# A change to a kernel

A Trainium2 kernel in Tile. Each change is traced through the code before it is run; then its result is given, and at the end why.

## The inputs

From the reference program:

~~~python
D_MODEL = 1024
BATCH = 1
SEQ = 512
DEPTH = 2
GRID_W = 64
CTX_LEN = 256
D_MIX = D_MODEL
D_RWKV = D_MIX // 4
RWKV_HEAD_DIM = 64
RWKV_HEADS = D_RWKV // RWKV_HEAD_DIM
DECAY_LORA = 64
ICL_LORA = 64
D_CONV = D_MIX // 4
CONV_WIDTH = 3
D_ATTN = D_MIX // 2
DIFF_HEAD_DIM = 64
DIFF_V_DIM = 2 * DIFF_HEAD_DIM
DIFF_HEADS = D_ATTN // DIFF_V_DIM
Q_BLOCK = 128
ROPE_THETA = 10000.0
ROPE_AXIS_DIM = DIFF_HEAD_DIM // 2
NORM_EPS = 1e-6
RWKV_GN_EPS = 64e-5
IN_SPLITS = (D_RWKV, D_RWKV, D_RWKV, DECAY_LORA, DECAY_LORA, ICL_LORA, ICL_LORA, D_RWKV,
             D_CONV, D_CONV, D_CONV, D_CONV,
             D_ATTN, D_ATTN, D_ATTN, D_ATTN)
D_IN = 4 * D_RWKV + 2 * DECAY_LORA + 2 * ICL_LORA + 4 * D_CONV + 4 * D_ATTN
CHUNK = 64
N_LEFT_CHUNKS = 8
BAND = (N_LEFT_CHUNKS + 1) * CHUNK
HEAD_DIM = 64
N_HEADS_A = 8
N_HEADS_B = 8
A_W = N_HEADS_A * HEAD_DIM
B_W = N_HEADS_B * HEAD_DIM
MIX_W = A_W + B_W
REL_CLIP = 256
LRU_WIDTH = D_MODEL
LRU_BLOCKS = 4
CONV_WIDTH_2 = 4
def setup_inputs(seed=0):
    out = dict(first_inputs(seed))
    for name, value in second_inputs(seed + 1).items():
        if name != "x":
            out[name + "_2"] = value
    return out
def setup_inputs(seed=0):
    import zlib
    import numpy as np
    out = dict(_drawn_inputs(seed))
    spreads = {}
    factors = {'rwkv_w_up': 5.761,
     'rwkv_ln_g': 3.906,
     'rwkv_ln_b': 30.235,
     'diff_subln_g': 2.734,
     'rg_b_a_2': 58.555,
     'rg_b_i_2': 27.394}
    for name, (base, spread) in spreads.items():
        noise = np.random.default_rng([zlib.crc32(name.encode()), seed]).standard_normal(out[name].shape)
        drawn = base * np.exp(spread * noise) if base else spread * noise
        out[name] = __import__('jax').numpy.asarray(drawn.astype(out[name].dtype))
    for name, factor in factors.items():
        out[name] = (out[name] * factor).astype(out[name].dtype)
    return out
~~~

## The kernel

This version passes the check below. Parts that the changes do not touch are left out, as marked.

~~~python
import math
from contextlib import ExitStack
import numpy as np
import concourse.bass as bass
import concourse.tile as tile
from concourse import mybir
F32 = mybir.dt.float32
F32R = mybir.dt.float32r
I32 = mybir.dt.int32
AF = mybir.ActivationFunctionType
ALU = mybir.AluOpType
AX = mybir.AxisListType
PSUM = bass.MemoryType.PSUM
DRAM = bass.MemoryType.DRAM
P = 128
D = 1024
KC = 8
TL = 512
TC = 256
WP = (1,1,0,1,0,1)
T = TL + TC
DEPTH = 2
DFF = 2816
NF = DFF // P
EPS = 1e-6
HALVES = (slice(0, 256), slice(256, 512))
GN_EPS = 64e-5
# ... lines 28 to 30 left out
class Pack:
    def __init__(self):
        self.parts, self.off, self.n = [], {}, 0
    def add(self, name, arr):
        arr = np.ascontiguousarray(np.asarray(arr, np.float32))
        assert arr.shape[0] == P and arr.ndim == 2, (name, arr.shape)
        self.off[name] = (self.n, arr.shape[1])
        self.parts.append(arr)
        self.n += arr.shape[1]
    def array(self):
        return np.ascontiguousarray(np.concatenate(self.parts, axis=1))
def rope_tables():
    rows = TL // 64
    row = np.repeat(np.arange(rows, dtype=np.float32), 64)
    col = np.tile(np.arange(64, dtype=np.float32), rows)
    inv = (10000.0 ** (-np.arange(0, 32, 2, dtype=np.float32) / np.float32(32))).astype(np.float32)
    cos = np.zeros((P, TL), np.float32)
    sin = np.zeros((P, TL), np.float32)
# ... lines 49 to 52 left out
        ang = (pos * inv[e % 16]).astype(np.float32)
        cos[p] = np.cos(ang)
        sin[p] = np.sin(ang) * (-1.0 if e < 16 else 1.0)
    return cos, sin
def const_pack0():
    k = Pack()
    k.add("ident", np.eye(P))
    k.add("ones", np.ones((P, P)))
    return k
def const_pack():
    k = Pack()
    i = np.arange(P)
    same = (i[:, None] // 64) == (i[None, :] // 64)
    k.add("bd", same)
    k.add("hd", (i[:, None] // 64) == np.arange(2)[None, :])
    k.add("cen", np.eye(P) - same / 64.0)
    s = (i % 64)[:, None]
    t = np.arange(64)[None, :]
    for d in (0, 1):
        lt = (s < t) if d == 0 else (s > t)
        le = (s <= t) if d == 0 else (s >= t)
        db = (s // 16) == (t // 16)
        k.add(f"ms{d}", lt)
        k.add(f"mi{d}", le)
        k.add(f"mo{d}", lt & ~db)
    sel = np.zeros((P, 2))
    sel[[0, 2], 0] = 1
    sel[[1, 3], 1] = 1
    k.add("sel4", sel)
    k.add("db", ((i % 64) // 16)[:, None] == np.arange(4)[None, :])
    tt = np.arange(512)
    k.add("rs0", np.broadcast_to((tt % 64 != 0).astype(np.float32), (P, 512)))
    even = (i < 64).astype(np.float32)[:, None]
    k.add("even", even)
    k.add("odd", 1.0 - even)
    cos, sin = rope_tables()
    k.add("cos", cos)
    k.add("sin", sin)
    return k
def param_pack(a):
    k = Pack()
    for l in range(DEPTH):
        for n in ("norm_pre_g", "norm_post_g"):
            k.add(f"{n}{l}", _cols(a[n][l]).T)
        k.add(f"mod_b{l}", _cols(a["mod_b"][l]).T)
        for n in ("rwkv_w0", "rwkv_a0"):
            k.add(f"{n}{l}", _cols(a[n][l]).reshape(4, P).T)
        for n in ("rwkv_k_k", "rwkv_k_a", "rwkv_ln_g", "rwkv_ln_b"):
            k.add(f"{n}{l}", _cols(a[n][l]).T)
        k.add(f"rwkv_r_k{l}", np.asarray(a["rwkv_r_k"][l]).reshape(2, P).T)
        k.add(f"conv_w{l}", _cols(a["conv_w"][l]).reshape(6, P).T)
        k.add(f"subln{l}", np.asarray(a["diff_subln_g"][l]).reshape(P, 1))
        k.add(f"dlam{l}", np.concatenate([np.asarray(a["diff_lambda"][l]).T, np.zeros((64, 4), np.float32)], 0))
        for n in ("norm_mix_pre_2", "norm_mix_post_2", "norm_ffn_pre_2", "norm_ffn_post_2"):
            k.add(f"{n}{l}", _cols(a[n][l]).T)
    k.add("rg_conv_w", _cols(np.asarray(a["rg_conv_w_2"])[0, :, 0, :]).reshape(32, P).T)
    for n in ("rg_conv_b_2", "rg_lambda_2"):
        k.add(n, _cols(a[n][0]).T)
    for n in ("rg_b_a_2", "rg_b_i_2"):
        k.add(n, np.asarray(a[n][0]).reshape(8, P).T)
    return k
def _wt(w, nk=8):
    K, N = w.shape
    return np.ascontiguousarray(w.reshape(K // (P * nk), nk, P, N // P, P).transpose(3, 0, 2, 1, 4))
# ... lines 117 to 124 stand in the diff
    o["wout"] = np.stack([_wt(a["w_out"][l])[:, 0] for l in range(2)])
    o["wup"] = np.ascontiguousarray(np.stack([a["rwkv_w_up"].reshape(2, P, 256), a["rwkv_a_up"].reshape(2, P, 256)], 2))
    o["wv"] = np.ascontiguousarray(a["w_in"][:, :, 26 * P:30 * P].reshape(2, 2, 4, P, 2, 256).transpose(0, 4, 1, 3, 2, 5))
    aw = a["attn_w_in_2"][0]
    o["win2"] = _wt(np.concatenate([aw[:, 0:1024], aw[:, 1536:2560]], 1))[:, 0]
    vw = np.concatenate([aw[:, 1024:1536], aw[:, 2560:3072]], 1)
    o["wv2"] = np.ascontiguousarray(vw.reshape(2, 4, P, 4, 256).transpose(3, 0, 2, 1, 4))
    rb = np.pad(a["attn_rel_bias_2"][0], ((0, 0), (127, 127)), mode="edge")
    pi_, mi_ = np.arange(P)[:, None], np.arange(512)[None, :]
    o["bias2"] = np.ascontiguousarray(rb[:, np.minimum(pi_ - mi_ + 384, 383) + 383])
# ... lines 135 to 137 left out
    o["rgg"] = np.ascontiguousarray(g.reshape(4, 2, 2, P, 256).transpose(0, 3, 1, 2, 4))
    o["rgout"] = _wt(a["rg_w_out_2"][0])[:, 0]
    o["fg"] = np.stack([_wt(a["ffn_w_gate_2"][l])[:, 0] for l in range(2)])
    o["fu"] = np.stack([_wt(a["ffn_w_up_2"][l])[:, 0] for l in range(2)])
    o["fd"] = np.stack([np.ascontiguousarray(a["ffn_w_down_2"][l].reshape(NF, P, KC, P).transpose(2, 1, 0, 3)) for l in range(2)])
    o["params"] = param_pack(a).array()
    o["consts"] = const_pack().array()
    o["consts0"] = const_pack0().array()
    return o
POFF = None
def _offsets():
    z = lambda *s: np.zeros(s, np.float32)
    dummy = dict(norm_pre_g=z(2, D), norm_post_g=z(2, D), mod_b=z(2, 3 * D), rwkv_w0=z(2, 2, 256), rwkv_a0=z(2, 2, 256),
                 rwkv_k_k=z(2, 256), rwkv_k_a=z(2, 256), rwkv_ln_g=z(2, 256), rwkv_ln_b=z(2, 256), rwkv_r_k=z(2, 4, 64),
                 conv_w=z(2, 3, 256), diff_subln_g=z(2, P), diff_lambda=z(2, 4, 64), norm_mix_pre_2=z(2, D),
                 norm_mix_post_2=z(2, D), norm_ffn_pre_2=z(2, D), norm_ffn_post_2=z(2, D), rg_conv_w_2=z(1, 4, 1, D),
                 rg_conv_b_2=z(1, D), rg_lambda_2=z(1, D), rg_b_a_2=z(1, 4, 256), rg_b_i_2=z(1, 4, 256))
    return param_pack(dummy).off, const_pack().off, const_pack0().off
class Kern:
    def __init__(self, es, tc, ins, out, dbg=None, upto=99):
        self.es, self.tc, self.nc = es, tc, tc.nc
        self.i, self.out, self.dbg_aps, self.upto = ins, out, dbg or {}, upto
        self.poff, self.coff, self.c0off = _offsets()
        self.uid = 0
        self.rb = 1
        self.cb = 2
        self.ntmp = 3
        self.nst = 5
        self.nax = 2
        self.wpool = False
    def dbg(self, name, ap):
        if name in self.dbg_aps:
            self.nc.sync.dma_start(out=self.dbg_aps[name], in_=ap)
    def pool(self, name, side=None, space=None, es=None):
        self.uid += 1
        kw = dict(name=f"{name}{self.uid}", bufs=1, reuse_waits="tile")
        if side is not None:
            kw["side"] = side
        if space is not None:
            kw["space"] = space
        return (es or self.es).enter_context(self.tc.tile_pool(**kw))
    def t(self, pool, shape, tag, bufs=1, dt=F32):
        self.uid += 1
        return pool.tile(list(shape), dt, tag=tag, name=f"{tag}_{self.uid}", bufs=bufs)
    def setup(self):
        nc = self.nc
        self.cp = self.pool("const")
        n = sum(w for _, w in self.poff.values())
        self.par = self.t(self.cp, [P, n], "par")
        n = sum(w for _, w in self.c0off.values())
# ... lines 188 to 195 stand in the diff
    def c(self, name):
        if name in self.c0off:
            o, w = self.c0off[name]
            return self.con0[:, o:o + w]
        o, w = self.coff[name]
        return self.con[:, o:o + w]
    def load_w(self, src, nk=8, ncol=P, keep=None):
        nc = self.nc
        raw = self.t(self.wp, [P, nk, ncol], "wraw", self.wb[0])
        nc.sync.dma_start(out=raw, in_=src)
        pool, n = keep or (self.wp, self.wb[1])
        hi = self.t(pool, [P, nk, ncol], "whi", n, F32R)
        lo = self.t(pool, [P, nk, ncol], "wlo", n, F32R)
        nc.scalar.copy(out=hi, in_=raw)
        (nc.gpsimd if self.wpool else nc.vector).tensor_tensor(out=lo, in0=raw, in1=hi.bitcast(F32), op=ALU.subtract)
        return hi, lo
    def split(self, hi, lo, src):
        self.nc.scalar.copy(out=hi, in_=src)
        self.nc.vector.tensor_tensor(out=lo, in0=src, in1=hi.bitcast(F32), op=ALU.subtract)
    def gemm(self, ps, wl, mov, total=None):
        nc = self.nc
        tot = sum(nk for _, _, nk in wl)
        kc = 0
        for hi, lo, nk in wl:
            for k in range(nk):
                for (w, sel) in ((hi, 0), (hi, 1), (lo, 0)):
                    for pp, mv in zip(ps, mov):
                        nc.tensor.matmul(pp, lhsT=w[:, k, :], rhs=mv(kc)[sel], start=(kc == 0 and w is hi and sel == 0),
                                         stop=(kc == tot - 1 and w is lo))
                kc += 1
    def rsqrt_cols(self, pool, src, n, eps=None, floor=None):
        nc = self.nc
        T_ = lambda s, dt=F32: self.t(pool, [P, 24], "rq" + s, 2, dt)[:, 0:n]
        v, m, y = T_("v"), T_("m"), T_("y")
        if eps is not None:
            nc.vector.tensor_scalar(out=v, in0=src, scalar1=float(eps), scalar2=None, op0=ALU.add)
        else:
            nc.vector.tensor_scalar(out=v, in0=src, scalar1=float(floor), scalar2=None, op0=ALU.max)
        nc.vector.tensor_scalar(out=m.bitcast(I32), in0=v.bitcast(I32), scalar1=1, scalar2=None, op0=ALU.logical_shift_right)
        nc.vector.tensor_scalar(out=y.bitcast(I32), in0=m.bitcast(I32), scalar1=-1.0, scalar2=float(0x5F3759DF), op0=ALU.mult, op1=ALU.add)
        for _ in range(3):
            nc.vector.tensor_tensor(out=m, in0=y, in1=y, op=ALU.mult)
            nc.vector.scalar_tensor_tensor(out=m, in0=m, scalar=-0.5, in1=v, op0=ALU.mult, op1=ALU.mult)
            nc.vector.scalar_tensor_tensor(out=y, in0=m, scalar=1.5, in1=y, op0=ALU.add, op1=ALU.mult)
        return y
    def tok_sum(self, ps, sqs, n):
        nc = self.nc
# ... lines 243 to 248 stand in the diff
            dg = self.t(pool, [P, P], "dg", 2)
            nc.vector.tensor_scalar(out=dg, in0=self.c("ident"), scalar1=cols[:, b:b + 1], scalar2=None, op0=ALU.mult)
            nc.tensor.matmul(ps[:, b * P:b * P + P], lhsT=self.c("ones"), rhs=dg, start=True, stop=True)
    def heads_bcast(self, pool, ps, cols):
        nc = self.nc
        dg = self.t(pool, [P, 2, 64], "dg", 2)
        nc.vector.tensor_copy(out=dg, in_=cols.unsqueeze(2).broadcast_to([P, 2, 64]))
        nc.tensor.transpose(ps, dg.rearrange("p a b -> p (a b)"), self.c("ident"))
    def rw_alloc(self, l, es):
        nc = self.nc
        rp = self.rp = self.pool("rw", es=es)
        R = self.R = {}
        for n in ("r", "v", "m0", "m1", "ks0", "ks1", "ys0", "ys1"):
            R[n] = self.dp.tile([P, 2, T], F32, tag=f"rw{n}_{l}", name=f"rw{n}_{l}", bufs=1)
# ... lines 263 to 268 left out
        nc.vector.tensor_scalar(out=q[:, 0:4], in0=self.pc(f"rwkv_w0{l}", 0, 4), scalar1=0.5, scalar2=None, op0=ALU.mult)
# ... lines 270 to 296 left out
    def rw_keys(self, l, ks, st):
        nc, R, rp = self.nc, self.R, self.rp
        q = R["coef"]
        pt = self.t(self.pa, [P, 512], "ax", self.nax)
        for hp in range(2):
            sq = self.t(st, [P, T], "st", self.nst)
# ... lines 303 to 306 left out
        for hp in range(2):
            mm = [self.t(st, [P, T], "st", self.nst) for _ in range(2)]
# ... lines 309 to 325 left out
        ps = self.t(self.pa, [P, 8, 64], "ax", self.nax)
# ... lines 327 to 334 left out
        nc.scalar.copy(out=vt, in_=ps)
        return vt
    def rw_stage(self, l, d, st, with_y):
# ... lines 338 to 342 left out
        par = R["n"] % self.rb
# ... lines 344 to 348 left out
        for j, src in ((0, "lw"), (1, "la")):
            ps = self.t(pa, [P, 512], "ax", self.nax)
            th = tmp()
            for hp in range(2):
                nc.tensor.matmul(ps[:, hp * 256:hp * 256 + 256], lhsT=R["wup"][dh, j, hp * 128:hp * 128 + 128], rhs=R[src][dh, sl],
                                 start=True, stop=True)
                nc.scalar.activation(th[:, hp * 256:hp * 256 + 256], ps[:, hp * 256:hp * 256 + 256], AF.Tanh, scale=0.5,
                                     bias=q[:, 4 * j + 2 * d + hp:4 * j + 2 * d + hp + 1])
# ... lines 357 to 365 left out
        if d == 0:
            pc, pv, edge, last = pp[:, :, 1:65], pp[:, :, 0:64], pp[:, :, 0:1], pp[:, :, 64:65]
        else:
            pc, pv, edge, last = pp[:, :, 0:64], pp[:, :, 1:65], pp[:, :, 64:65], pp[:, :, 0:1]
        nc.gpsimd.memset(edge, 1.0)
        nc.scalar.activation(pc, cu, AF.Exp)
        nc.scalar.activation(pi, cu, AF.Exp, scale=-1.0)
        plast = self.t(rp, [P, 8], "plast", 3)
        nc.vector.tensor_copy(out=plast, in_=last.rearrange("p a b -> p (a b)"))
        G = self.t(rp, [P, 8, 2, 64], "G", self.rb)
# ... lines 376 to 434 left out
        nc.scalar.copy(out=X[:, 1, :, :], in_=X[:, 0, :, :].rearrange("p i j -> p j i"))
# ... lines 436 to 445 left out
        ps = self.t(pa, [P, 8, 64], "tx", 1)
# ... lines 447 to 512 left out
    def rw_readout(self, l, tb, zsrc, pool, ax, put):
# ... lines 514 to 523 left out
        ps = ax()
        nc.tensor.matmul(ps, lhsT=self.c("cen"), rhs=yc, start=True, stop=True)
        nc.scalar.copy(out=yc, in_=ps)
        nc.scalar.activation(y1, ps, AF.Square, scale=0.125)
        pt = ax()
# ... lines 529 to 532 left out
        rs = self.rsqrt_cols(self.cp, pt[:, 0:8], 8, eps=GN_EPS)
        ps = ax()
# ... lines 535 to 546 left out
        ps = ax()
        nc.tensor.matmul(ps, lhsT=self.c("bd"), rhs=bp, start=True, stop=True)
# ... lines 549 to 556 left out
    def mod_setup(self):
        nc = self.nc
        sc = self.t(self.cp, [P, KC, 2], "silc")
        nc.scalar.activation(sc, self.cct, AF.Tanh, scale=0.5)
        nc.vector.scalar_tensor_tensor(out=sc.rearrange("p a b -> p (a b)"), in0=sc.rearrange("p a b -> p (a b)"), scalar=1.0,
                                       in1=self.cct.rearrange("p a b -> p (a b)"), op0=ALU.add, op1=ALU.mult)
        nc.vector.tensor_scalar(out=sc, in0=sc, scalar1=0.5, scalar2=None, op0=ALU.mult)
        self.c4 = self.t(self.cp, [P, KC, 4], "c4", 1, F32R)
        nc.scalar.copy(out=self.c4[:, :, 0:2], in_=sc)
        nc.vector.tensor_tensor(out=self.c4[:, :, 2:4], in0=sc, in1=self.c4[:, :, 0:2].bitcast(F32), op=ALU.subtract)
        self.mod = [self.t(self.cp, [P, 24, 2], f"mod{l}") for l in range(2)]
    def mod_block(self, l, nb):
        nc = self.nc
        ps = self.t(self.pm, [P, 512], "mm", self.nmm)
        for pcx in range(4):
            hi, lo = self.load_w(self.i["modw"][l, nb, :, pcx * 2:pcx * 2 + 2, :], nk=2, ncol=512)
            for k in range(2):
                kc = pcx * 2 + k
                nc.tensor.matmul(ps[0:4, :], lhsT=self.c4[:, kc, :], rhs=hi[:, k, :], start=kc == 0, stop=False)
                nc.tensor.matmul(ps[0:4, :], lhsT=self.c4[:, kc, :], rhs=lo[:, k, :], start=False, stop=kc == 7)
        row = self.t(self.wp, [4, 512], "wraw", self.wb[0])
        nc.scalar.copy(out=row, in_=ps[0:4, :])
        pt = self.t(self.pm, [P, 4, 2], "mm", self.nmm)
        for c in range(4):
# ... lines 581 to 612 stand in the diff
        ps, mv = [], []
        out = [None, None]
        for g, (on, s) in enumerate(((lat, slice(0, 512)), (ctx, slice(512, 768)))):
            if on:
                t = self.t(self.pm, [P, 512], "mm", self.nmm)[:, 0:s.stop - s.start]
                out[g] = t
                ps.append(t)
                mv.append(lambda kc, s=s: (hi[:, kc, s], lo[:, kc, s]))
        self.gemm(ps, [(wh, wl, 8)], mv)
        return out
    def silu2(self, dst, ps, pool):
        nc = self.nc
        n = ps.shape[-1]
        th = self.t(pool, [P, 512], "sth", 1)[:, 0:n]
        nc.scalar.activation(th, ps, AF.Tanh, scale=0.5)
        nc.vector.scalar_tensor_tensor(out=dst, in0=th, scalar=1.0, in1=ps, op0=ALU.add, op1=ALU.mult)
    def layer(self, l):
        nc, tc = self.nc, self.tc
        self.wpool = WP[0]
        last = l == DEPTH - 1
        W = self.i["win"][l]
        dt = lambda nm, n=T: self.dp.tile([P, n], F32, tag=f"{nm}_{l}", name=f"{nm}_{l}", bufs=1)
# ... lines 635 to 639 left out
                D_[f"{n}{h}"] = dt(f"{n}{h}")
        for b in range(6):
            D_[f"v{b}"] = dt(f"v{b}", 512)
        self.D_ = D_
        ctxo = not last
        with ExitStack() as es:
# ... lines 646 to 672 stand in the diff
            self.rw_alloc(l, es)
            R = self.R
            def rput(dst, ps):
                if ps[0] is not None:
                    nc.scalar.copy(out=dst[:, 256:768], in_=ps[0])
                if ps[1] is not None:
                    nc.vector.tensor_copy(out=dst[:, 0:256], in_=ps[1])
# ... lines 680 to 683 left out
            self.rw_keys(l, ks, st)
# ... lines 685 to 688 left out
            for n, base, cx in (("r", 0, ctxo), ("v", 4, True)):
                for hp in range(2):
                    s = ST()
                    rput(s, self.proj(W[base + hp], ctx=cx))
# ... lines 693 to 731 left out
            for h in range(4):
# ... lines 733 to 747 left out
                ps = self.proj(W[30 + h], ctx=ctxo)
                s = ST()
                self.silu2(s[:, 0:512], ps[0], st)
                n = 512
                if ctxo:
                    self.silu2(s[:, 512:768], ps[1], st)
                    n = T
                nc.sync.dma_start(out=D_[f"z{h}"][:, 0:n], in_=s[:, 0:n])
            hi, lo = self.h
            for half in range(2):
                pcs = [self.load_w(self.i["wv"][l, half, p_], nk=4, ncol=256) for p_ in range(2)]
                for b in range(6):
                    ps = self.t(self.pm, [P, 512], "mm", self.nmm)[:, 0:256]
                    tk = slice(b * 128, b * 128 + 128)
                    for kc in range(8):
                        wh, wl = pcs[kc // 4]
                        k = kc % 4
                        nc.tensor.matmul(ps, lhsT=hi[:, kc, tk], rhs=wh[:, k, :], start=kc == 0, stop=False)
                        nc.tensor.matmul(ps, lhsT=hi[:, kc, tk], rhs=wl[:, k, :], start=False, stop=False)
                        nc.tensor.matmul(ps, lhsT=lo[:, kc, tk], rhs=wh[:, k, :], start=False, stop=kc == 7)
# ... lines 768 to 773 stand in the diff
            self.attn_phase(l, es)
            if self.upto < l + 0.4:
                return
            self.outproj_phase(l, es)
    def attn_phase(self, l, es):
        nc = self.nc
        self.wpool = WP[1]
        last = l == DEPTH - 1
# ... lines 782 to 784 left out
        self.yh = [(self.t(yp, [P, T], f"yhi{c}", 1, F32R), self.t(yp, [P, T], f"ylo{c}", 1, F32R)) for c in range(8)]
        n = TL if last else T
        with ExitStack() as e2:
            p2 = self.pool("ps2", space=PSUM, es=e2)
            pa = self.pool("paa", space=PSUM, es=e2)
            self.pm, self.nmm = pa, 1
            ap = self.pool("at", es=e2)
            AXT = lambda: self.t(pa, [P, 512], "ax", 2)
# ... lines 793 to 796 left out
            nc.tensor.matmul(pl[:, 0:2], lhsT=self.c("ones"), rhs=pr, start=True, stop=True)
# ... lines 798 to 811 left out
            for h in range(4):
# ... lines 813 to 831 left out
                for qp in range(2 if last else 3):
                    k0 = 0 if qp < 2 else 512
                    nk = T - k0
                    nb = nk // 128
# ... lines 836 to 855 left out
                    for qi in range(2):
# ... lines 857 to 864 left out
                        for b0 in range(0, nb, 4):
                            b1 = min(nb, b0 + 4)
                            pt = AXT()
# ... lines 868 to 887 left out
                cols = self.rsqrt_cols(self.cp, v_, n // P, eps=EPS)
                nc.vector.tensor_tensor(out=cols, in0=cols, in1=r_, op=ALU.mult)
                nc.vector.tensor_tensor(out=osb[:, 0:n], in0=osb[:, 0:n], in1=z[:, 0:n], op=ALU.mult)
                for a in range(0, n, 512):
                    b = min(n, a + 512)
                    bc = AXT()
# ... lines 894 to 901 left out
    def post_gemm(self, pieces, mov, grp, x, y, gain, nh, np_, keep=None, after=None):
        nc = self.nc
        n = x.shape[-1]
        acc = self.t(np_, [P, n], "acc")
        wide = [slice(0, 512)] + ([slice(512, n)] if n > 512 else [])
        def put(m, s, p_):
            nc.vector.tensor_copy(out=y[:, m, s], in_=p_)
            if m == 0:
                nc.scalar.activation(acc[:, s], p_, AF.Square, scale=1.0 / 32)
            else:
                for a in range(s.start, s.stop, 256):
                    sq = self.t(np_, [P, 256], "sq8", 4)
                    nc.scalar.activation(sq, p_[:, a - s.start:a - s.start + 256], AF.Square, scale=1.0 / 32)
                    nc.gpsimd.tensor_tensor(out=acc[:, a:a + 256], in0=acc[:, a:a + 256], in1=sq, op=ALU.add)
        for m in range(KC - nh):
            wl = [self.load_w(ap, nk=nk) + (nk,) for ap, nk in pieces(m)]
            ps = [self.t(self.pm, [P, 512], "mm", self.nmm)[:, 0:s.stop - s.start] for s in wide]
            self.gemm(ps, wl, [lambda kc, s=s: mov(kc, s) for s in wide])
            for s, p_ in zip(wide, ps):
                put(m, s, p_)
        wls = [[self.load_w(ap, nk=nk, keep=keep) + (nk,) for ap, nk in pieces(m)] for m in range(KC - nh, KC)]
        for s, g in grp:
            for m in range(KC - nh, KC):
                ps = self.t(self.pm, [P, 512], "mm", self.nmm)[:, 0:s.stop - s.start]
                self.gemm([ps], wls[m - KC + nh], [lambda kc: mov(kc, s)])
                with self.tc.high_priority():
                    put(m, s, ps)
            with self.tc.high_priority():
                nb = (s.stop - s.start) // P
                pt = self.t(self.pm, [P, 512], *self.nt)
                self.tok_sum(pt, [acc[:, s]], nb * P)
                cols = self.rsqrt_cols(self.cp, pt[:, 0:nb], nb, eps=EPS)
                bc = self.t(self.pm, [P, 512], *self.nt)[:, 0:nb * P]
                self.bcast(np_, bc, cols, nb)
                for m in range(KC):
                    nc.vector.scalar_tensor_tensor(out=y[:, m, s], in0=y[:, m, s], scalar=gain(m, g), in1=bc, op0=ALU.mult, op1=ALU.mult)
                    nc.vector.tensor_tensor(out=x[:, m, s], in0=x[:, m, s], in1=y[:, m, s], op=ALU.add)
                    if after is not None:
                        after(m, s)
            yield s, g
    def sq_stats(self, x, s, np_):
        nc = self.nc
        n = s.stop - s.start
        acc = self.t(np_, [P, n], "acc2", 1)
        for kc in range(KC):
            sq = acc if kc == 0 else self.t(np_, [P, 256], "sq8", 4)[:, 0:n]
            nc.scalar.activation(sq, x[:, kc, s], AF.Square, scale=1.0 / 32)
            if kc:
                nc.gpsimd.tensor_tensor(out=acc, in0=acc, in1=sq, op=ALU.add)
        pt = self.t(self.pm, [P, 512], *self.nt)
        self.tok_sum(pt, [acc], n)
        return self.rsqrt_cols(self.cp, pt[:, 0:n // P], n // P, eps=EPS)
    def outproj_phase(self, l, es):
        nc = self.nc
# ... lines 956 to 980 stand in the diff
        g = self.pc(f"{gname}{l}", kc)
        nc.scalar.activation(hi[:, kc, s], self.x[:, kc, s], AF.Copy, scale=g)
        nc.vector.scalar_tensor_tensor(out=lo[:, kc, s], in0=self.x[:, kc, s], scalar=g, in1=hi[:, kc, s].bitcast(F32), op0=ALU.mult, op1=ALU.subtract)
    def prenorm_stats(self, s):
        nc = self.nc
        b = s.start // P
        cols = self.sq_stats(self.x, s, self.np_)
        nc.vector.tensor_copy(out=self.rsc[:, b:b + 2], in_=cols)
        bc = self.t(self.pm, [P, 512], *self.nt)[:, 0:256]
        self.bcast(self.np_, bc, cols, 2)
        nc.scalar.copy(out=self.rsb[:, s], in_=bc)
    def new_h(self):
        self.h = (self.t(self.hp_, [P, KC, TL], "hhi", 1, F32R), self.t(self.hp_, [P, KC, TL], "hlo", 1, F32R))
        self.rsb = self.t(self.np_, [P, TL], "rsb", 1)
# ... lines 995 to 997 left out
    def proj2m(self, ws, halves=True, ps=None):
        hi, lo = self.h
        wl = [self.load_w(w) for w in ws]
        ps = ps or [self.t(self.pm, [P, 512], "mm", self.nmm) for _ in ws]
# ... lines 1002 to 1021 left out
        self.wp, self.wb = self.pool("wts2", es=es), (2, 3)
        self.np_ = self.pool("nrm", es=es)
        self.hp_ = self.pool("h2", es=es)
    def attn2(self):
        nc = self.nc
        self.wpool = WP[3]
        with ExitStack() as es:
            yp = self.pool("y2", es=es)
            yh = [(self.t(yp, [P, TL], f"yhi{c}", 1, F32R), self.t(yp, [P, TL], f"ylo{c}", 1, F32R)) for c in range(8)]
            with ExitStack() as e2:
                pa = self.pm = self.pool("pa2", space=PSUM, es=e2)
                self.nmm, self.nt = 2, ("ax", 6)
                AXT = lambda: self.t(pa, [P, 512], "ax", 6)
# ... lines 1035 to 1040 left out
                hi, lo = self.h
                tri = self.t(ap, [P, 128], "tri", 1, F32R)
                m8 = self.t(ap, [P, 128], "m8", 1, F32R)
                nc.vector.tensor_scalar(out=m8, in0=self.c("ones"), scalar1=-8.0, scalar2=None, op0=ALU.mult)
# ... lines 1045 to 1048 left out
                def values(part, g):
                    vhi = self.t(ap, [P, 4, 256], "vhi", 2, F32R)
                    vlo = self.t(ap, [P, 4, 256], "vlo", 2, F32R)
                    pcs = [self.load_w(self.i["wv2"][part * 2 + g, p_], nk=4, ncol=256) for p_ in range(2)]
                    for b in range(4):
                        if b == 2:
                            yield vhi, vlo
                        ps = self.t(self.pm, [P, 512], "mm", self.nmm)[:, 0:256]
                        tk = slice(b * 128, b * 128 + 128)
                        for kc in range(8):
                            wh, wl = pcs[kc // 4]
                            k = kc % 4
                            nc.tensor.matmul(ps, lhsT=hi[:, kc, tk], rhs=wh[:, k, :], start=kc == 0, stop=False)
                            nc.tensor.matmul(ps, lhsT=hi[:, kc, tk], rhs=wl[:, k, :], start=False, stop=False)
                            nc.tensor.matmul(ps, lhsT=lo[:, kc, tk], rhs=wh[:, k, :], start=False, stop=kc == 7)
                        rc = self.rsc[:, b:b + 1]
                        nc.scalar.activation(vhi[:, b, :], ps, AF.Copy, scale=rc)
                        nc.vector.scalar_tensor_tensor(out=vlo[:, b, :], in0=ps, scalar=rc, in1=vhi[:, b, :].bitcast(F32),
                                                       op0=ALU.mult, op1=ALU.subtract)
                    yield vhi, vlo
# ... lines 1069 to 1118 left out
    def chunk_attn(self, ap, AXT, qk, hp, vhi, vlo, c64):
# ... lines 1120 to 1131 left out
        for qb in range(4):
# ... lines 1133 to 1150 left out
            for e in range(2):
                pt = AXT()
# ... lines 1153 to 1163 left out
    def stick_front(self, ap, AXT, qk, e):
# ... lines 1165 to 1171 left out
        for kb in (3, 2, 1, 0):
# ... lines 1173 to 1175 left out
            for i, (x, y) in enumerate(((kh, qh), (kh, ql), (kl, qh))):
                mm = nc.tensor.matmul(zp, lhsT=x[h, kb * 128:kb * 128 + 128], rhs=y[h, q], start=i == 0 and kb != 1, stop=i == 2,
                                      skip_group_check=kb in (1, 3))
                if i == 0 and kb == 3:
                    first = mm
                if i == 0 and kb == 1:
                    self.tc.add_manual_dep(mm.ins, first.ins.name, mybir.DependencyInfo(mybir.DependencyClass.NoSync, mybir.DependencyReason.DATA),
                                           reason="start flag")
# ... lines 1184 to 1194 left out
    def stick_back(self, ap, AXT, front, vhi, vlo, c64, tri, m8):
# ... lines 1196 to 1198 left out
        for kb in (3, 2, 1, 0):
# ... lines 1200 to 1202 left out
            for w, k2 in lst:
                for src in (nh, nl):
                    nc.tensor.matmul(zp[:, (k2 - kb) * 128:n], lhsT=w, rhs=src[:, self.OFF[k2]:self.OFF[k2 + 1]], start=False, stop=True,
                                     skip_group_check=True)
# ... lines 1207 to 1214 left out
        self.wpool = WP[4]
# ... lines 1216 to 1232 left out
    def rglru(self):
        nc = self.nc
        self.wpool = WP[5]
        with ExitStack() as es:
            yp = self.pool("y3", es=es)
            yh = [(self.t(yp, [P, TL], f"yhi{c}", 1, F32R), self.t(yp, [P, TL], f"ylo{c}", 1, F32R)) for c in range(8)]
            with ExitStack() as e2:
# ... lines 1240 to 1256 left out
                for blk in range(4):
# ... lines 1258 to 1274 left out
                    for j in range(2):
# ... lines 1276 to 1308 left out
                        nc.scalar.activation(g, gn, AF.Square)
                        nc.vector.tensor_scalar(out=g, in0=g, scalar1=0.044715, scalar2=1.0, op0=ALU.mult, op1=ALU.add)
                        nc.gpsimd.tensor_tensor(out=g, in0=g, in1=gn, op=ALU.mult)
                        nc.scalar.activation(g, g, AF.Tanh, scale=math.sqrt(2.0 / math.pi))
                        nc.vector.scalar_tensor_tensor(out=g, in0=g, scalar=1.0, in1=gn, op0=ALU.add, op1=ALU.mult)
                        nc.vector.scalar_tensor_tensor(out=g, in0=g, scalar=0.5, in1=hs, op0=ALU.mult, op1=ALU.mult)
                        self.split(yh[c][0], yh[c][1], g)
            self.gemm_out(lambda m: [(self.i["rgout"][m], 8)], lambda kc, s: (yh[kc][0][:, s], yh[kc][1][:, s]), "norm_mix_post_2", 1, 3, ("norm_ffn_pre_2", 1))
def build(tc, aps, out, dbg=None, upto=99):
    with ExitStack() as es:
        K = Kern(es, tc, aps, out, dbg, upto)
# ... lines 1320 to 1326 stand in the diff
            if upto >= 1:
                K.layer(1)
        if upto >= 2:
            with ExitStack() as e2:
                K.second_setup(e2)
                K.attn2()
                if upto >= 3:
                    K.ffn(0)
                if upto >= 4:
                    K.rglru()
                if upto >= 5:
                    K.ffn(1)
# ... lines 1339 to 1344 stand in the diff
    arrays = {f"in_{k}_dram": v for k, v in prep(inputs).items()}
    nc = bacc.Bacc("TRN2", target_bir_lowering=False, num_devices=1)
    aps = {k[3:-5]: nc.dram_tensor(k, v.shape, mybir.dt.from_np(v.dtype), kind="ExternalInput").ap() for k, v in arrays.items()}
    out = nc.dram_tensor("out_0_dram", (P, KC, TL), F32, kind="ExternalOutput").ap()
    with tile.TileContext(nc) as tc:
# ... lines 1350 to 1352 left out
    return np.ascontiguousarray(y.transpose(1, 0, 2).reshape(D, TL).T)[None]
~~~

## The check

Each version is built for the chip and then run in the instruction-level simulator with its race detector on. The run must end, and the outputs must be finite and agree with the reference within bounds. A version can fail by a data race, a semaphore race, a deadlock, NaN or inf, wrong values, a read of memory that it has not written, or a refusal by the build. The simulator fills memory that was never written with NaN and refuses most reads of bytes that still belong to an earlier tile. Tile gives a tile its slot at its first write; tiles of one tag take their slots in the order in which the code first writes them, while other ready work may be reordered; a deadlock over slots is found when the kernel is built.

## Change 1, to the kernel above

~~~diff
--- before.py
+++ after.py
@@ -117,8 +117,7 @@
 def prep(inputs):
     a = {k: np.asarray(v) for k, v in inputs.items()}
     o = {}
-    o["xT"] = np.ascontiguousarray(a["x"][0].T.reshape(KC, P, TL).transpose(1, 0, 2))
-    o["ctxT"] = np.ascontiguousarray(a["ctx"][0].T.reshape(KC, P, TC).transpose(1, 0, 2))
+    o["xT"] = np.ascontiguousarray(np.concatenate([a["x"][0], a["ctx"][0]], 0).T.reshape(KC, P, T).transpose(1, 0, 2))
     o["cc"] = np.ascontiguousarray(np.stack([a["c"][0], a["c_ctx"]], -1).reshape(KC, P, 2).transpose(1, 0, 2))
     o["modw"] = np.ascontiguousarray(a["mod_w"].reshape(2, KC, P, 6, 512).transpose(0, 3, 2, 1, 4))
     o["win"] = np.stack([_wt(a["w_in"][l])[:, 0] for l in range(2)])
@@ -188,8 +187,6 @@
         self.con0 = self.t(self.cp, [P, n], "con0")
         self.cct = self.t(self.cp, [P, KC, 2], "cct")
         nc.sync.dma_start(out=self.cct, in_=self.i["cc"])
-        nc.sync.dma_start(out=self.par, in_=self.i["params"])
-        nc.sync.dma_start(out=self.con0, in_=self.i["consts0"])
     def pc(self, name, j=0, n=1):
         o, w = self.poff[name]
         return self.par[:, o + j:o + j + n]
@@ -243,6 +240,16 @@
         for b in range(n // P):
             for i, sq in enumerate(sqs):
                 nc.tensor.matmul(ps[:, b:b + 1], lhsT=sq[:, b * P:b * P + P], rhs=self.c("ones")[:, 0:1], start=i == 0, stop=i == len(sqs) - 1)
+    def tok_sum2(self, st, sq, i):
+        ps = st[0]
+        for b in range(sq.shape[-1] // P):
+            mm = self.nc.tensor.matmul(ps[:, b:b + 1], lhsT=sq[:, b * P:b * P + P], rhs=self.c("ones")[:, 0:1], start=i == 0 and b == 0,
+                                       stop=i == KC - 1, skip_group_check=True)
+            if i == 0 and b == 0:
+                st["first"] = mm
+            elif i == 0:
+                self.tc.add_manual_dep(mm.ins, st["first"].ins.name, mybir.DependencyInfo(mybir.DependencyClass.NoSync, mybir.DependencyReason.DATA),
+                                       reason="start flag")
     def bcast(self, pool, ps, cols, nb):
         nc = self.nc
         for b in range(nb):
@@ -581,32 +588,58 @@
             nc.tensor.matmul(pt[:, c, :], lhsT=row[:, c * 128:c * 128 + 128], rhs=self.c("sel4")[0:4, :], start=True, stop=True)
         nc.vector.tensor_tensor(out=self.mod[l][:, nb * 4:nb * 4 + 4, :], in0=pt,
                                 in1=self.pc(f"mod_b{l}", nb * 4, 4).unsqueeze(2).broadcast_to([P, 4, 2]), op=ALU.add)
-    def prenorm_mod(self, l, x, hp_):
-        nc = self.nc
-        hi = self.t(hp_, [P, KC, T], "hhi", 1, F32R)
-        lo = self.t(hp_, [P, KC, T], "hlo", 1, F32R)
-        grp = ((slice(0, 512), 0), (slice(512, 768), 1))
-        tp = self.pool("pn", es=self.pes)
+    def new_hm(self, side_es):
+        hp_ = self.pool("h", side="right", es=side_es)
+        self.h = (self.t(hp_, [P, KC, T], "hhi", 1, F32R), self.t(hp_, [P, KC, T], "hlo", 1, F32R))
+    def mod_gain(self, l, pool):
+        G = self.G = self.t(pool, [P, KC, 2], "G1")
+        for i in range(2):
+            k = slice(4 * i, 4 * i + 4)
+            self.nc.vector.scalar_tensor_tensor(out=G[:, k], in0=self.mod[l][:, 8 + 4 * i:12 + 4 * i, :], scalar=1.0,
+                                                in1=self.pc(f"norm_pre_g{l}", 4 * i, 4).unsqueeze(2).broadcast_to([P, 4, 2]), op0=ALU.add, op1=ALU.mult)
+    def mod_chunk(self, l, kc, s, g, t):
+        nc = self.nc
+        hi, lo = self.h
+        nc.scalar.activation(t, t, AF.Identity, scale=self.G[:, kc, g:g + 1], bias=self.mod[l][:, kc, g:g + 1])
+        nc.scalar.copy(out=hi[:, kc, s], in_=t)
+        (nc.gpsimd if kc % 2 else nc.vector).tensor_tensor(out=lo[:, kc, s], in0=t, in1=hi[:, kc, s].bitcast(F32), op=ALU.subtract)
+    def first_norm(self, es):
+        nc = self.nc
+        xp = self.pool("x0", es=es)
+        x = self.t(xp, [P, KC, T], "x0")
+        for kc in range(KC):
+            nc.sync.dma_start(out=x[:, kc, :], in_=self.i["xT"][:, kc, :])
+            if kc == 0:
+                nc.sync.dma_start(out=self.con0, in_=self.i["consts0"])
+                nc.sync.dma_start(out=self.par, in_=self.i["params"])
+        acc = self.t(xp, [P, T], "acc")
+        for kc in range(KC):
+            sq = acc if kc == 0 else self.t(xp, [P, T], "sq", 2)
+            nc.scalar.activation(sq, x[:, kc, :], AF.Square, scale=1.0 / 32)
+            if kc:
+                nc.gpsimd.tensor_tensor(out=acc, in0=acc, in1=sq, op=ALU.add)
         pt = self.t(self.pm, [P, 512], "mm", self.nmm)
-        sq = self.t(tp, [P, KC, T], "sq")
+        self.tok_sum(pt, [acc], T)
+        cols = self.rsqrt_cols(self.cp, pt[:, 0:6], 6, eps=EPS)
+        rb = self.t(xp, [P, T], "rb")
+        for a, b in ((0, 512), (512, 768)):
+            bc = self.t(self.pm, [P, 512], "mm", self.nmm)[:, 0:b - a]
+            self.bcast(xp, bc, cols[:, a // P:b // P], (b - a) // P)
+            nc.scalar.copy(out=rb[:, a:b], in_=bc)
         for kc in range(KC):
-            nc.scalar.activation(sq[:, kc, :], x[:, kc, :], AF.Square, scale=1.0 / 32)
-        self.tok_sum(pt, [sq[:, kc, :] for kc in range(KC)], T)
-        cols = self.rsqrt_cols(self.cp, pt[:, 0:6], 6, eps=EPS)
-        rs = [self.t(self.pm, [P, 512], "mm", self.nmm)[:, 0:s.stop - s.start] for s, g in grp]
-        for s, g in grp:
-            self.bcast(tp, rs[g], cols[:, s.start // P:s.stop // P], (s.stop - s.start) // P)
-        G = self.t(tp, [P, KC, 2], "G1")
-        nc.vector.tensor_scalar(out=G, in0=self.mod[l][:, 8:16, :], scalar1=1.0, scalar2=None, op0=ALU.add)
-        nc.vector.tensor_tensor(out=G, in0=G, in1=self.pc(f"norm_pre_g{l}", 0, 8).unsqueeze(2).broadcast_to([P, KC, 2]), op=ALU.mult)
+            (nc.gpsimd if kc % 2 else nc.vector).tensor_tensor(out=x[:, kc, :], in0=x[:, kc, :], in1=rb, op=ALU.mult)
+        self.mod_setup()
+        wp, wb = self.wp, self.wb
+        self.wp, self.wb = self.pool("wm", es=es), (6, 3)
+        for i in range(2):
+            for nb in (i, 2 + i):
+                self.mod_block(0, nb)
+        self.wp, self.wb = wp, wb
+        self.mod_gain(0, xp)
         for kc in range(KC):
-            h = self.t(tp, [P, T], "h32", 3)
-            for s, g in grp:
-                nc.vector.tensor_tensor(out=h[:, s], in0=x[:, kc, s], in1=rs[g], op=ALU.mult)
-                nc.vector.tensor_scalar(out=h[:, s], in0=h[:, s], scalar1=G[:, kc, g:g + 1], scalar2=self.mod[l][:, kc, g:g + 1],
-                                        op0=ALU.mult, op1=ALU.add)
-            self.split(hi[:, kc, :], lo[:, kc, :], h)
-        return hi, lo
+            for s, g in ((slice(0, 512), 0), (slice(512, 768), 1)):
+                self.mod_chunk(0, kc, s, g, x[:, kc, s])
+        nc.sync.dma_start(out=self.con, in_=self.i["consts"])
     def proj(self, w, lat=True, ctx=True):
         hi, lo = self.h
         wh, wl = self.load_w(w)
@@ -646,27 +679,14 @@
             self.pm = self.pool("pm", space=PSUM, es=es)
             self.pa = self.pool("pa", space=PSUM, es=es)
             self.nmm = 3
-            hpool = self.pool("h", es=es)
-            with ExitStack() as pes:
-                self.pes = pes
-                if l == 0:
-                    xp = self.pool("x0", es=pes)
-                    x = self.t(xp, [P, KC, T], "x0")
-                    for kc in range(KC):
-                        nc.sync.dma_start(out=x[:, kc, 0:512], in_=self.i["xT"][:, kc, :])
-                        nc.sync.dma_start(out=x[:, kc, 512:768], in_=self.i["ctxT"][:, kc, :])
-                    nc.sync.dma_start(out=self.con, in_=self.i["consts"])
-                    self.mod_setup()
-                    for nb in range(4):
-                        self.mod_block(0, nb)
-                else:
-                    x = self.x
-                self.h = self.prenorm_mod(l, x, hpool)
             if l == 0:
-                self.dbg("h0", self.h[0].bitcast(F32))
+                self.hes = ExitStack()
+                self.new_hm(self.hes)
+                with ExitStack() as pes:
+                    self.wpool = False
+                    self.first_norm(pes)
+                    self.wpool = WP[0]
             else:
-                self.xs = self.dp.tile([P, KC, TL], F32, tag="xs", name="xs", bufs=1)
-                nc.sync.dma_start(out=self.xs, in_=self.x[:, :, 0:512])
                 self.xes.close()
             st = self.pool("st", es=es)
             ST = lambda: self.t(st, [P, T], "st", self.nst)
@@ -768,6 +788,7 @@
                     s = self.t(st, [P, 512], "sz", 1)
                     nc.scalar.copy(out=s[:, 0:256], in_=ps)
                     nc.sync.dma_start(out=D_[f"v{b}"][:, half * 256:half * 256 + 256], in_=s[:, 0:256])
+        self.hes.close()
         if self.upto < l + 0.2:
             return
         with ExitStack() as es:
@@ -956,25 +977,51 @@
         self.wpool = WP[2]
         last = l == DEPTH - 1
         n = TL if last else T
+        if not last:
+            self.hes = ExitStack()
+            self.new_hm(self.hes)
         self.xes = ExitStack()
         xpool = self.pool("x", side="right", es=self.xes)
         self.x = x = self.t(xpool, [P, KC, n], "x")
         if l == 0:
-            nc.sync.dma_start(out=x[:, :, 0:512], in_=self.i["xT"])
-            nc.sync.dma_start(out=x[:, :, 512:768], in_=self.i["ctxT"])
+            nc.sync.dma_start(out=x, in_=self.i["xT"])
         else:
             nc.sync.dma_start(out=x[:, :, 0:512], in_=self.xs)
         with ExitStack() as e2:
             self.pm = self.pool("pmo", space=PSUM, es=e2)
-            self.nmm, self.nt = 4, ("nt", 1)
+            self.nmm, self.nt = 5, ("nt", 3)
             op = self.pool("op", es=e2)
             gg = self.t(op, [P, KC, 2], "gg")
             nc.vector.tensor_tensor(out=gg, in0=self.mod[l][:, 16:24, :], in1=self.pc(f"norm_post_g{l}", 0, 8).unsqueeze(2).broadcast_to([P, KC, 2]), op=ALU.mult)
             y = self.t(op, [P, KC, n], "y")
             grp = [(slice(0, 256), 0), (slice(256, 512), 0)] + ([] if last else [(slice(512, 768), 1)])
-            for _ in self.post_gemm(lambda m: [(self.i["wout"][l, m], 8)], lambda kc, s: (self.yh[kc][0][:, s], self.yh[kc][1][:, s]),
-                                    grp, x, y, lambda m, g: gg[:, m, g:g + 1], 2, op):
-                pass
+            after = None
+            if not last:
+                self.mod_gain(l + 1, op)
+                self.xs = self.dp.tile([P, KC, TL], F32, tag="xs", name="xs", bufs=1)
+            pts = {}
+            def after(m, s):
+                if last:
+                    return
+                if m == 0:
+                    pts[0] = self.t(self.pm, [P, 512], *self.nt)
+                sq = self.t(op, [P, 256], "sq8", 4)
+                nc.scalar.activation(sq, x[:, m, s], AF.Square, scale=1.0 / 32)
+                self.tok_sum2(pts, sq, m)
+            for s, g in self.post_gemm(lambda m: [(self.i["wout"][l, m], 8)], lambda kc, s: (self.yh[kc][0][:, s], self.yh[kc][1][:, s]),
+                                       grp, x, y, lambda m, g: gg[:, m, g:g + 1], 2, op, (self.pool("wx", es=e2), 2), after):
+                if last:
+                    continue
+                if g == 0:
+                    nc.sync.dma_start(out=self.xs[:, :, s], in_=x[:, :, s])
+                with self.tc.high_priority():
+                    cols = self.rsqrt_cols(self.cp, pts[0][:, 0:2], 2, eps=EPS)
+                    bc = self.t(self.pm, [P, 512], *self.nt)[:, 0:256]
+                    self.bcast(op, bc, cols, 2)
+                    for kc in range(KC):
+                        t = self.t(op, [P, 256], "h32", 2)
+                        nc.vector.tensor_tensor(out=t, in0=x[:, kc, s], in1=bc, op=ALU.mult)
+                        self.mod_chunk(l + 1, kc, s, g, t)
     def prenorm_chunk(self, kc, s, gname, l):
         nc = self.nc
         hi, lo = self.h
@@ -1320,7 +1367,7 @@
         K.setup()
         K.dp = K.pool("dram", space=DRAM)
         with ExitStack() as e1:
-            K.wp, K.wb = K.pool("wts", es=e1), (3, 2)
+            K.wp, K.wb = K.pool("wts", es=e1), (2, 2)
             cp1 = K.pool("const1", es=e1)
             K.con = K.t(cp1, [P, sum(w for _, w in K.coff.values())], "con")
             K.layer(0)
@@ -1339,6 +1386,8 @@
         if "xd" in K.dbg_aps:
             K.dbg("xd", K.x if upto < 1 else K.x[:, :, 0:512])
         K.xes.close()
+        if upto < 1:
+            K.hes.close()
 def kernel(**inputs):
     import concourse.bacc as bacc
     from concourse.bass_utils import run_bass_kernel_spmd
~~~

### Trace

**Step 1. Hunks in order.**
- `prep`: `xT` becomes `[P, KC, 768]`, with `ctxT` dropped.
- `setup`: the loads of `par` and `con0` leave.
- `tok_sum2`: new; accumulates two or more columns of one PSUM tile over eight calls, with one start flag.
- `prenorm_mod` is replaced by `new_hm` (pool "h", right side), `mod_gain`, `mod_chunk` and `first_norm`. The last loads `x`, `con0` and `par`, runs `mod_setup` and four `mod_block` calls from a pool "wm", and loads `con` at its end.
- `layer`: layer 0 calls `new_hm` and `first_norm`; layer 1 only closes `xes`. `hes.close()` comes after the first block.
- `outproj_phase`: for layer 0 it makes layer 1's `h`, stores `xs`, and normalises; tags "mm" 5 and "nt" 3; new pool "wx".
- `build`: `wb` goes from (3, 2) to (2, 2); `hes` is closed when `upto < 1`.

**Step 2. The input layout.** `np.concatenate([x, ctx], 0)` is `[768, 1024]`; its transpose reshapes to `[8, 128, 768]`, then `[128, 8, 768]`. `x[:, kc, :]` takes `[128, 768]`, and outproj's `x` with n = 768 takes the whole array. Columns 0:512 are latent and 512:768 context, as before. Both printed users of `ctxT` are gone.

**Step 3. Moved `par` and `con0`.** Who reads them before the new loads? Before `first_norm`, layer 0 makes pools and calls `new_hm`, which issues nothing that reads them. Inside, both loads come in the kc = 0 trip. The first reader, `tok_sum` with `self.c("ones")`, follows the whole loop; `ones` and `ident` are in `const_pack0`, hence in `con0`. `bcast` reads both later. `mod_block` reads `pc("mod_b0")` later still. Tile orders these reads behind the DMAs.

**Step 4. Moved `con`.** The removed block issued `nc.sync.dma_start(out=self.con, in_=self.i["consts"])` before `self.mod_setup()` and its `mod_block` calls. The new one issues it as the last statement of `first_norm`, after the `mod_chunk` loop. Does anything in between read `con`?

`mod_block` has `nc.tensor.matmul(pt[:, c, :], lhsT=row[:, c * 128:c * 128 + 128], rhs=self.c("sel4")[0:4, :], ...)`. `c(name)` tests `name in self.c0off`; that dictionary comes from `const_pack0().off`, which adds only "ident" and "ones". "sel4" is added in `const_pack`, so the call falls through to `self.con[:, o:o + w]`.

By hand, the columns before it are bd 128, hd 2, cen 128, and six masks of 64 = 384, so sel4 is columns 642:644 of `con`. Trip i = 0, nb = 0 reads partitions 0:4 of those columns for c = 0..3; nb = 2, 1, 3 do the same. That is sixteen matmuls reading `con`.

Who has written `con` by then? `build` makes it with `K.t(cp1, ...)` and calls `K.layer(0)`; `setup` loads only `cct`. The printed path from `layer`'s entry to `first_norm` holds `new_hm` and pool creation; lines 635 to 639 stand among the DRAM tile definitions. The only visible load is the one at the end. In program order that DMA comes after the sixteen reads, so Tile sees a write after a read and can only hold the load behind the matmuls. No schedule puts the bytes in first.

The bytes are therefore unwritten when the first such matmul reads them. If the read executed, NaN would pass through `pt` into `mod[0]`, then into `G` and `h`. The read itself is the earlier event.

**Step 5. Gain order.** nb goes 0, 2, 1, 3 and writes `mod` rows 0:4, 8:12, 4:8, 12:16. `mod_gain` reads 8:12 and 12:16; `mod_chunk` reads rows 0:8 as shifts. Every row is produced by name, apart from step 4's input.

**Step 6. `mod[1]` in outproj.** `mod_gain(1, op)` now runs in layer 0. The old layer 1 read `mod[1]` at its start, and neither printed outproj nor `build` fills it; so its blocks lie in omitted lines of layer 0 before outproj. Those lines cannot be inspected.

**Step 7. `tok_sum2`.** For m = 0, b = 0 starts and clears the bank's bits; b = 1 has no start and overwrites where bits are clear. The Trainium skill's PSUM page allows one `first_mm` per bank with later groups in disjoint columns. The added dependency keeps b = 1 behind b = 0 on the TensorE queue, whose matmuls keep program order. For m = 4 and m = 7 each column accumulates behind its own earlier write. The flags hold.

**Step 8. PSUM slots.** Outproj holds 5 "mm" + 3 "nt" = 8 banks. Per group, "nt" is first written as statistics, broadcast, `pts`, next broadcast. The fourth takes the first's slot, free once `rsqrt_cols` has read it. The next group's tiles wait on finished readers only. No cycle appears.

**Step 9. SBUF in outproj, layer 0, in bytes.** const about 3,328; `con` 8,768; wts 24,576; `yh` 49,152; `h` 49,152; `x` 24,576; op (y 24,576, acc 3,072, sq8 4,096, h32 2,048, dg 1,024, two of 64) 34,944; wx 16,384. The sum is 210,880 against about 212,992 (208 KiB). It fits as far as printed; lines 782 to 784 may add to it.

**Step 10. Pool lifetimes and operands.** On the right side `h` is opened before `x`; layer 1 closes `xes` first, then `hes`. In layer 1's outproj `last` keeps a new `h` from being made. The new GpSimd operations in `first_norm` and `mod_chunk` take `x`, `rb`, `t`, `hi` and `lo`, all in SBUF, so the ban on PSUM is kept.

**Step 11. Weighing.** Steps 7 to 10 leave only unseen lines as risk. Step 4 is certain on every schedule: sel4 is read from `con` before any write of `con` is issued. The forecast is a read of never-written memory at the first `mod_block`; NaN is its consequence, and a refusal at build over the same read is the lesser alternative.

Verdict before the run: it reads memory that it has not written, or goes out of bounds (chance of passing: 3 in 100).

### Result

The version read memory that it had not written, or went out of bounds.

~~~text
RuntimeError: Attempt to read data for sbuf tensor con_8_70 (id: 9) accessed memory that's uninitialized
~~~

## Trying a fix

Step 4 found this fault. The message's sbuf tensor con_8_70 is `con`, whose `sel4` columns the first `mod_block` reads before the closing DMA of `first_norm` writes them. A repair must issue that load ahead of the blocks, as just before `self.mod_setup()`.

~~~diff
--- before.py
+++ after.py
@@ -629,4 +629,5 @@
         for kc in range(KC):
             (nc.gpsimd if kc % 2 else nc.vector).tensor_tensor(out=x[:, kc, :], in0=x[:, kc, :], in1=rb, op=ALU.mult)
+        nc.sync.dma_start(out=self.con, in_=self.i["consts"])
         self.mod_setup()
         wp, wb = self.wp, self.wb
@@ -640,5 +641,4 @@
             for s, g in ((slice(0, 512), 0), (slice(512, 768), 1)):
                 self.mod_chunk(0, kc, s, g, x[:, kc, s])
-        nc.sync.dma_start(out=self.con, in_=self.i["consts"])
     def proj(self, w, lat=True, ctx=True):
         hi, lo = self.h
~~~

The DMA now precedes all sixteen `sel4` matmuls in program order, so Tile makes each wait for it. The load still follows those of `x`, `con0` and `par`. It adds no tile, bytes or bank: `con` already had its own slot. The remaining risk is a second fault hidden by the early stop, in the outproj statistics or in the omitted lines that use `h` or the pools; the printed counts fit, so a pass is likely. Chance of passing: 88 in 100.

The patched version passed the check.

The pass confirms that loading `con` ahead of the blocks ends the uninitialized read, and the check found no second fault behind it; the patched version was not run on a chip. The patch cures the fault. It gives up the change's late place for the load of `con`, and the rest of the change stands; of the blocks' work the `sel4` matmuls have to wait for that DMA. Moving `sel4` into `const_pack0` is another place to mend, so the sentence that a repair must issue the load ahead of the blocks was too strong; no run tested that other repair.

## Why change 1 failed

The rule is that bytes are read only after their writer; it comes from the check. The order comes from the code, because Tile orders accesses to the same bytes as the code writes them. Before the change, the load of `con` stood ahead of `self.mod_setup()` and protected the `sel4` reads.

A chip would be harmed too (not run): the matmul would multiply whatever SBUF held and put it in `mod[0]`, and so in `h`.

The trace in hindsight. The forecast was right, and by the real cause. Step 4 decided it; its offsets 642:644 and its sixteen matmuls recount correctly.

Step 9 recounts correctly as far as the code is printed. `par` has 266 columns, 1,064 bytes padded to 1,088; with `con0` 1,024, `cct` 64, `silc` 64, `c4` 128, the two `mod` tiles 384 and the `rsqrt_cols` tags 576 that makes 3,328, so the sum is 210,880, under about 208 KiB.

Step 6 rested on left-out lines for the fill of `mod[1]`, and step 9 on lines 782 to 784. The failing run stopped too early to settle the fill of `mod[1]`. The patched version leaves those phases as the change made them and passed, so neither was a fault in the check.

Step 10's list of operands is incomplete: the new GpSimd addition in `first_norm` takes `acc` and `sq`. Both are in SBUF too, so its conclusion stands.

To carry over. When a constant load is moved later, resolve each name looked up by the code it now follows, helpers included, to the tile that really holds it; here `sel4` sat in the late pack, not the early one.
